# A change to a kernel

A Trainium2 kernel in Tile. Each change is traced through the code before it is run; then its result is given, and at the end why.

## The inputs

From the reference program:

~~~python
D_MODEL = 1024
BATCH = 1
SEQ = 512
DEPTH = 2
MIX_WIDTH = D_MODEL
ATTN_WIDTH = MIX_WIDTH // 2
SSM_WIDTH = MIX_WIDTH - ATTN_WIDTH
DIFF_HEAD_DIM = 64
DIFF_V_DIM = 2 * DIFF_HEAD_DIM
DIFF_N_HEADS = ATTN_WIDTH // DIFF_V_DIM
QK_WIDTH = DIFF_N_HEADS * 2 * DIFF_HEAD_DIM
V_WIDTH = DIFF_N_HEADS * DIFF_V_DIM
Q_BLOCK = 128
ROPE_THETA = 10000.0
SSM_GROUP = 16
SSM_N_GROUPS = SSM_WIDTH // SSM_GROUP
SSM_STATE = 64
DT_MIN = 0.001
DT_MAX = 0.1
IN_WIDTH = 2 * QK_WIDTH + V_WIDTH + SSM_WIDTH
D_FF = 4 * D_MODEL
ALPHA = (2.0 * DEPTH) ** 0.25
BETA = (8.0 * DEPTH) ** -0.25
LN_EPS = 1e-5
RMS_EPS = 1e-5
kernel_name = "hybrid_diffattn_s5_deepnorm"
_drawn_inputs = setup_inputs
def setup_inputs(seed: int = 0) -> dict:
    key = jax.random.key(seed)
    ks = jax.random.split(key, 24)
    f32 = jnp.float32
    nrm = lambda k, shape, s: jax.random.normal(k, shape, f32) * s
    G, P, C = SSM_N_GROUPS, SSM_STATE, SSM_GROUP
    n_idx = jnp.arange(P, dtype=f32)
    return {
        "x": nrm(ks[0], (BATCH, SEQ, D_MODEL), 1.0),
        "w_in": nrm(ks[1], (DEPTH, D_MODEL, IN_WIDTH), D_MODEL ** -0.5),
        "w_out": nrm(ks[2], (DEPTH, MIX_WIDTH, D_MODEL), BETA * MIX_WIDTH ** -0.5),
        "lam_qk": nrm(ks[3], (DEPTH, 4, DIFF_HEAD_DIM), 0.1),
        "subln_g": 1.0 + nrm(ks[4], (DEPTH, DIFF_V_DIM), 0.02),
        "ssm_lam_re": -0.5 + nrm(ks[5], (DEPTH, G, P), 0.01),
        "ssm_lam_im": jnp.pi * n_idx + nrm(ks[6], (DEPTH, G, P), 0.01),
        "ssm_log_dt": jax.random.uniform(ks[7], (DEPTH, G), f32, math.log(DT_MIN), math.log(DT_MAX)),
        "ssm_b_re": nrm(ks[8], (DEPTH, G, P, C), (2.0 * C) ** -0.5),
        "ssm_b_im": nrm(ks[9], (DEPTH, G, P, C), (2.0 * C) ** -0.5),
        "ssm_c_re": nrm(ks[10], (DEPTH, G, C, P), 2.0 ** -0.5),
        "ssm_c_im": nrm(ks[11], (DEPTH, G, C, P), 2.0 ** -0.5),
        "ssm_d": nrm(ks[12], (DEPTH, G, C), 1.0),
        "glu_w": nrm(ks[13], (DEPTH, SSM_WIDTH, SSM_WIDTH), SSM_WIDTH ** -0.5),
        "glu_b": nrm(ks[14], (DEPTH, SSM_WIDTH), 0.01),
        "ln1_g": 1.0 + nrm(ks[15], (DEPTH, D_MODEL), 0.02),
        "ln1_b": nrm(ks[16], (DEPTH, D_MODEL), 0.02),
        "w_ff1": nrm(ks[17], (DEPTH, D_MODEL, D_FF), D_MODEL ** -0.5),
        "w_ff2": nrm(ks[18], (DEPTH, D_FF, D_MODEL), BETA * D_FF ** -0.5),
        "ln2_g": 1.0 + nrm(ks[19], (DEPTH, D_MODEL), 0.02),
        "ln2_b": nrm(ks[20], (DEPTH, D_MODEL), 0.02),
    }
def setup_inputs(seed=0):
    import zlib
    import numpy as np
    out = dict(_drawn_inputs(seed))
    spreads = {}
    factors = {'lam_qk': 5.349,
     'subln_g': 8.0,
     'ssm_lam_re': 200.0,
     'glu_b': 200.0,
     'ssm_lam_im': 37.08,
     'ssm_log_dt': 41.936,
     'ssm_b_re': 49.84,
     'ssm_b_im': 49.368,
     'ssm_c_re': 50.584,
     'ssm_c_im': 50.048,
     'glu_w': 2.767}
    for name, (base, spread) in spreads.items():
        noise = np.random.default_rng([zlib.crc32(name.encode()), seed]).standard_normal(out[name].shape)
        drawn = base * np.exp(spread * noise) if base else spread * noise
        out[name] = __import__('jax').numpy.asarray(drawn.astype(out[name].dtype))
    for name, factor in factors.items():
        out[name] = (out[name] * factor).astype(out[name].dtype)
    return out
~~~

## The kernel

This version passes the check below. Parts that the changes do not touch are left out, as marked.

~~~python
import math
from contextlib import ExitStack, nullcontext
import numpy as np
import concourse.bass as bass
import concourse.tile as tile
from concourse import mybir
from concourse._compat import with_exitstack
F32 = mybir.dt.float32
F32R = mybir.dt.float32r
BF16 = mybir.dt.bfloat16
AF = mybir.ActivationFunctionType
ALU = mybir.AluOpType
AX = mybir.AxisListType
P = 128
D = 1024
SEQ = 512
L = 2
NH = 4
NB = SEQ // P
KD = D // P
T = 4
NP_ = 16
SC = 16
EPS = 1e-5
ALPHA = (2.0 * L) ** 0.25
MAGIC = 12582912.0
INV2PI = 0.15915494309189535
C1 = 6.28125
C2 = 0.0019340515136718750
C3 = 2 * math.pi - C1 - C2
SQ2PI = math.sqrt(2.0 / math.pi)
@with_exitstack
def trunk(ctx, tc, x, xt, w_qkv, w_u, w_glu, w_out, w_ff1, w_ff2, lam_qk, subln, lam_s, bc_s, d_s, glu_b,
          ln, cst, out, dbg=None):
    nc = tc.nc
    PE, V, A, G = nc.tensor, nc.vector, nc.scalar, nc.gpsimd
    PS = bass.MemoryType.PSUM
    const = ctx.enter_context(tc.tile_pool(name="const", bufs=1))
# ... lines 39 to 99 stand in the diff
    V.tensor_tensor(lqp, lqt[:, :, :, 0, :], lqt[:, :, :, 1, :], op=ALU.mult)
    lqs = const.tile([P, L, 2], F32, name="lqs")
    V.tensor_reduce(out=lqs, in_=lqp, axis=AX.X, op=ALU.add)
    lqe = const.tile([P, L, 2], F32, name="lqe")
    A.activation(lqe, lqs, AF.Exp)
    nlam = const.tile([P, L], F32, name="nlam")
    V.tensor_tensor(nlam, lqe[:, :, 1], lqe[:, :, 0], op=ALU.subtract)
    gsub = const.tile([P, L], F32, name="gsub")
    nc.sync.dma_start(out=gsub, in_=subln)
    for l in range(L):
        li = 0.8 - 0.6 * math.exp(-0.3 * l)
        V.tensor_scalar(nlam[:, l:l + 1], nlam[:, l:l + 1], -li, None, op0=ALU.add)
        V.tensor_scalar(gsub[:, l:l + 1], gsub[:, l:l + 1], 1.0 - li, None, op0=ALU.mult)
    hb = const.tile([P, L, NB], F32, name="hb")
    nc.sync.dma_start(out=hb.rearrange("p a b -> p (a b)"), in_=glu_b)
    V.tensor_scalar(hb, hb, 0.5, None, op0=ALU.mult)
    dsk = const.tile([P, NL], F32, name="dsk")
    nc.sync.dma_start(out=dsk, in_=d_s)
    sm = const.tile([P, 3, NL], F32, name="sm")
    nc.sync.dma_start(out=sm.rearrange("p a b -> p (a b)"), in_=lam_s)
    cnt = [0]
    def t32():
        cnt[0] += 1
        return st0.tile([P, NL], F32, tag=f"sp{cnt[0]}", name=f"sp{cnt[0]}", bufs=1)
    def tt(a, b, op, o=None):
        if o is None:
            o = t32()
        V.tensor_tensor(o, a, b, op=op)
        return o
    def stt(a, s, b, op0, op1, o=None):
        if o is None:
            o = t32()
        V.scalar_tensor_tensor(out=o, in0=a, scalar=s, in1=b, op0=op0, op1=op1)
        return o
    def ts(a, s1, op0, s2=None, op1=None, o=None):
        if o is None:
            o = t32()
        if s2 is None:
            V.tensor_scalar(o, a, s1, None, op0=op0)
        else:
            V.tensor_scalar(o, a, s1, s2, op0=op0, op1=op1)
        return o
    def act(a, f, scale=1.0, o=None):
        if o is None:
            o = t32()
        A.activation(o, a, f, scale=scale)
        return o
    lre, lim = sm[:, 0, :], sm[:, 1, :]
    MU, AD, SU = ALU.mult, ALU.add, ALU.subtract
    dt = act(sm[:, 2, :], AF.Exp)
    xx = tt(lre, dt, MU)
    yy = tt(lim, dt, MU)
    ex = act(xx, AF.Exp)
    r4 = const.tile([P, NL], F32, name="r4")
    act(xx, AF.Exp, scale=4.0, o=r4)
    th = act(xx, AF.Tanh, scale=0.5)
    em1 = stt(ex, 1.0, th, AD, MU)
    kk = ts(yy, INV2PI, MU)
    kk = ts(kk, MAGIC, AD)
    kk = ts(kk, -MAGIC, AD)
    rr = stt(kk, -C1, yy, MU, AD)
    rr = stt(kk, -C2, rr, MU, AD)
    rr = stt(kk, -C3, rr, MU, AD)
    sh = act(rr, AF.Sin, scale=0.5)
    sq = act(rr, AF.Sin, scale=0.25)
    cm1 = stt(sh, -2.0, sh, MU, MU)
    cr = ts(cm1, 1.0, AD)
    chh = stt(sq, -2.0, sq, MU, MU)
    chh = ts(chh, 1.0, AD)
    sr = stt(sh, 2.0, chh, MU, MU)
    apr = const.tile([P, NL, T + 1], F32, name="apr")
    api = const.tile([P, NL, T + 1], F32, name="api")
    agr = const.tile([P, NL, T], F32, name="agr")
    agi = const.tile([P, NL, T], F32, name="agi")
# ... lines 174 to 177 left out
    for j in range(2, T + 1):
        p1 = tt(apr[:, :, j - 1], apr[:, :, 1], MU)
        p2 = tt(api[:, :, j - 1], api[:, :, 1], MU)
        tt(p1, p2, SU, apr[:, :, j])
        p1 = tt(apr[:, :, j - 1], api[:, :, 1], MU)
        p2 = tt(api[:, :, j - 1], apr[:, :, 1], MU)
        tt(p1, p2, AD, api[:, :, j])
    for j in range(T):
        V.tensor_copy(agr[:, :, j], apr[:, :, T - 1 - j])
        V.tensor_copy(agi[:, :, j], api[:, :, T - 1 - j])
    mre = tt(em1, cr, MU)
    mre = tt(mre, cm1, AD)
# ... lines 190 to 192 left out
    den = tt(d1, d2, AD)
    inv = t32()
    V.reciprocal(inv, den)
    n1 = tt(mre, lre, MU)
    n2 = tt(mim, lim, MU)
    n1 = tt(n1, n2, AD)
    cfr = const.tile([P, NL], F32, name="cfr")
    cfi = const.tile([P, NL], F32, name="cfi")
# ... lines 201 to 203 left out
    n1 = tt(n1, n2, SU)
    tt(n1, inv, MU, cfi)
    NBS, NST = 8, 16
    bsc = const.tile([P, NL, NBS], F32, name="bsc")
    bss = const.tile([P, NL, NBS], F32, name="bss")
    stc = const.tile([P, NL, NST], F32, name="stc")
    sts = const.tile([P, NL, NST], F32, name="sts")
    def dbl(c, s):
        c2 = stt(s, -2.0, s, MU, MU)
        c2 = ts(c2, 1.0, AD)
        s2 = stt(s, 2.0, c, MU, MU)
        return c2, s2
    ec, es = dbl(cr, sr)
    ec, es = dbl(ec, es)
    for (tc_, ts_, n) in ((bsc, bss, NBS), (stc, sts, NST)):
        V.memset(tc_[:, :, 0:1], 1.0)
        V.memset(ts_[:, :, 0:1], 0.0)
        m = 1
        while m < n:
            w = [P, NL, m]
            ecb = ec.unsqueeze(2).to_broadcast(w)
            esb = es.unsqueeze(2).to_broadcast(w)
            q = [st0.tile([P, NL, NBS], F32, tag=f"q{i}", name=f"q{i}", bufs=1)[:, :, :m] for i in range(4)]
            tt(tc_[:, :, :m], ecb, MU, q[0])
            tt(ts_[:, :, :m], esb, MU, q[1])
            tt(tc_[:, :, :m], esb, MU, q[2])
            tt(ts_[:, :, :m], ecb, MU, q[3])
            tt(q[0], q[1], SU, tc_[:, :, m:2 * m])
            tt(q[2], q[3], AD, ts_[:, :, m:2 * m])
# ... lines 233 to 239 stand in the diff
    for i in range(2):
        hx = big.tile([P, 2, 4, P], F32, name=f"hx{i}")
        mx = big.tile([P, 4, P], F32, name=f"mx{i}")
        for t_ in (hx, mx):
            G.memset(t_, 0.0)
        sets.append((hx, mx))
    bb = {}
    def ssm_layer_params(l):
        w = [P, NP_, SC]
        bt = slot().rearrange("p (r a c) -> p r a c", r=2, a=NP_)
        nc.sync.dma_start(out=bt.rearrange("p r a c -> p (r a c)"), in_=bc_s[l, :, 0:512])
        ct = const.tile([P, 2, NP_, SC], F32, tag="ct", name="ct", bufs=1)
        nc.sync.dma_start(out=ct.rearrange("p r a c -> p (r a c)"), in_=bc_s[l, :, 512:1024])
        bbt = const.tile([P, 2, NP_, SC], F32, tag="bbt", name="bbt", bufs=1)
        ls = slice(l * NP_, (l + 1) * NP_)
        cr_ = cfr[:, ls].unsqueeze(2).to_broadcast(w)
        ci_ = cfi[:, ls].unsqueeze(2).to_broadcast(w)
        q = slot().rearrange("p (r a c) -> p r a c", r=2, a=NP_)
        tt(bt[:, 0], cr_, MU, q[:, 0])
        tt(bt[:, 1], ci_, MU, q[:, 1])
        tt(q[:, 0], q[:, 1], SU, bbt[:, 0])
        tt(bt[:, 0], ci_, MU, q[:, 0])
        tt(bt[:, 1], cr_, MU, q[:, 1])
        tt(q[:, 0], q[:, 1], AD, bbt[:, 1])
        ts(ct[:, 1], -1.0, MU, o=ct[:, 1])
        bb[l] = (bbt[:, 0], bbt[:, 1], ct[:, 0], ct[:, 1])
    pars = {}
    def ssm_pars(l, qd):
        br, bi, c_re, c_in = bb[l]
        hx, mx = sets[qd % 2]
        psl = slice(qd * 4, qd * 4 + 4)
        al = slice(l * NP_ + qd * 4, l * NP_ + qd * 4 + 4)
        w = [P, 4, T, SC]
        def cmul(vr, vi, pr, pi, dst, opr, opi):
            vr = vr[:, psl].unsqueeze(2).to_broadcast(w)
            vi = vi[:, psl].unsqueeze(2).to_broadcast(w)
            pr = pr.unsqueeze(3).to_broadcast(w)
            pi = pi.unsqueeze(3).to_broadcast(w)
            q = []
            for i in range(2):
                q_ = slot().rearrange("p (r a t c) -> p r a t c", r=2, a=4, t=T)
                q += [q_[:, 0], q_[:, 1]]
            tt(vr, pr, MU, q[0])
            tt(vi, pi, MU, q[1])
            tt(vr, pi, MU, q[2])
# ... lines 285 to 317 stand in the diff
        b_s = bss[:, al].unsqueeze(2).to_broadcast(w2)
        s_c = stc[:, al].unsqueeze(3).to_broadcast(w2)
        s_s = sts[:, al].unsqueeze(3).to_broadcast(w2)
        q = slot().rearrange("p (a s b) -> p a s b", a=4, s=NST)
        tv = [t_.rearrange("p a (s b) -> p a s b", s=NST) for t_ in tab]
        tt(b_c, s_c, MU, tv[0])
        tt(b_s, s_s, MU, q)
        tt(tv[0], q, SU, tv[0])
        tt(b_c, s_s, MU, tv[1])
        tt(b_s, s_c, MU, q)
# ... lines 328 to 428 stand in the diff
        tpf = tp.rearrange("p a b -> p (a b)")
        mh, ml = slot(F32R), slot(F32R)
# ... lines 431 to 452 stand in the diff
            for j in range(4):
# ... lines 454 to 460 stand in the diff
        a1, a2 = sw(), sw()
        tt(c_, zr, MU, a1)
        tt(s_, zi, MU, a2)
        tt(a1[:, :, 0:P - 1], a2[:, :, 0:P - 1], SU, xr[:, :, 1:P])
        a3, a4 = sw(), sw()
# ... lines 466 to 517 stand in the diff
        V.bn_aggr(mv, st)
        ve = sb.tile([P, 1], F32, tag="ve", name="ve", bufs=2)
        ts(mv[:, 1:2], EPS, AD, o=ve)
        rt = sb.tile([P, 1], F32, tag="rt", name="rt", bufs=2)
        G.tensor_tensor(rt, ve, mhalf[:, 0:1], op=ALU.pow)
        for i in range(2):
            xh_ = xb[i]
            V.scalar_tensor_tensor(out=xh_, in0=xh_, scalar=mv[:, 0:1], in1=gb[i], op0=SU, op1=MU)
            V.scalar_tensor_tensor(out=xh_, in0=xh_, scalar=rt, in1=gb[2 + i], op0=MU, op1=AD)
            if which == 1:
                dst = out if last else xs[l + 1]
                nc.sync.dma_start(out=dst[b * P:(b + 1) * P, i * 512:(i + 1) * 512], in_=xh_)
        if last:
            return
        for i in range(2):
            tp = ps.tile([P, 4, P], F32, tag="t", name="tp", bufs=2)
            for j in range(4):
                k = 4 * i + j
                PE.transpose(tp[:, j, :], xb[i][:, j * P:(j + 1) * P], ident)
            hs = xTh[:, 4 * i:4 * i + 4, b * P:(b + 1) * P]
            ls_ = xTl[:, 4 * i:4 * i + 4, b * P:(b + 1) * P]
            A.copy(hs, tp)
            V.tensor_tensor(ls_, tp, hs.bitcast(F32), op=SU)
# ... lines 541 to 556 stand in the diff
                evac(half, b, acc)
                if half == 1 and fin is not None:
# ... lines 559 to 581 stand in the diff
        gb1 = ln_gb(l, 0)
        def evac1(half, b, acc):
            xh_ = xbs[b][half]
            stt(xh_, ALPHA, acc, MU, AD, xh_)
            V.bn_stats(sts_[b][:, half, :], xh_)
        nat(mix, lambda half, c: w_out[l, half, c], KORD, evac1, lambda b: lnorm(l, 0, b, xbs[b], sts_[b], gb1))
        gb2 = None
# ... lines 589 to 601 stand in the diff
                A.copy(hT[tI][0], r_)
# ... lines 603 to 608 stand in the diff
                    stt(xh_, ALPHA, acc, MU, AD, xh_)
                else:
                    tt(xh_, acc, AD, xh_)
                if q == 3:
                    V.bn_stats(sts_[b][:, half, :], xh_)
# ... lines 614 to 630 stand in the diff
    o = {}
    x = a["x"].reshape(512, 1024)
    o["x"] = x
    o["xt"] = x.T.reshape(8, 128, 512).transpose(1, 0, 2).reshape(128, 4096)
    w = a["w_in"].reshape(L, 4, 2, 128, 2048)
    q, k, v, u = (w[..., j * 512:(j + 1) * 512].reshape(L, 4, 2, 128, 4, 128) for j in range(4))
    qkv = np.stack([q, k, v], axis=5)
    o["w_qkv"] = qkv.transpose(0, 4, 1, 3, 2, 5, 6).reshape(L, 4, 4, 128, 768)
    o["w_u"] = a["w_in"][:, :, 1536:].reshape(L, 8, 128, 4, 128).transpose(0, 3, 2, 1, 4).reshape(L, 4, 128, 1024)
    g = a["glu_w"].reshape(L, 4, 128, 2, 2, 128)
    o["w_glu"] = g.transpose(0, 3, 2, 4, 1, 5).reshape(L, 2, 128, 1024)
    o["w_out"] = a["w_out"].reshape(L, 4, 2, 128, 2, 512).transpose(0, 4, 1, 3, 2, 5).reshape(L, 2, 4, 128, 1024)
    o["w_ff1"] = a["w_ff1"].reshape(L, 8, 128, 32, 128).transpose(0, 3, 2, 1, 4).reshape(L, 32, 128, 1024)
    o["w_ff2"] = (a["w_ff2"].reshape(L, 4, 4, 2, 128, 2, 512).transpose(0, 1, 5, 2, 4, 3, 6)
                  .reshape(L, 4, 2, 4, 128, 1024))
    o["lam_qk"] = a["lam_qk"].reshape(L * 4 * 64)
    o["subln"] = a["subln_g"].T
    def gp(z):
        return z.reshape(L, 16, 2, 64).transpose(2, 3, 0, 1).reshape(128, L * 16)
    ld = np.broadcast_to(a["ssm_log_dt"][:, :, None], (L, 32, 64))
    o["lam_s"] = np.concatenate([gp(a["ssm_lam_re"]), gp(a["ssm_lam_im"]), gp(ld)], axis=1)
    def bl(z):
        return z.reshape(L, 16, 2, 64, 16).transpose(0, 2, 3, 1, 4).reshape(L, 128, 256)
# ... lines 654 to 660 stand in the diff
                        np.concatenate([a["ln2_g"], a["ln2_b"]], axis=1)], axis=1)
    o["cst"] = _consts()
    return {k: np.ascontiguousarray(v) for k, v in o.items()}
_ORDER = ["x", "xt", "w_qkv", "w_u", "w_glu", "w_out", "w_ff1", "w_ff2", "lam_qk", "subln", "lam_s", "bc_s", "d_s",
          "glu_b", "ln", "cst"]
def kernel(**inputs):
    import concourse.bacc as bacc
    from concourse.bass_utils import run_bass_kernel_spmd
    nc = bacc.Bacc("TRN2", target_bir_lowering=False, num_devices=1)
    lay = _layout(inputs)
    arrays, args = {}, []
    for n in _ORDER:
        a = lay[n]
        arrays[f"in_{n}_dram"] = a
        args.append(nc.dram_tensor(f"in_{n}_dram", a.shape, mybir.dt.from_np(a.dtype), kind="ExternalInput").ap())
    o = nc.dram_tensor("out_0_dram", (512, 1024), F32, kind="ExternalOutput").ap()
    with tile.TileContext(nc) as tc:
        trunk(tc, *args, o)
    r = run_bass_kernel_spmd(nc, [arrays], core_ids=[0])
    return r.results[0]["out_0_dram"].reshape(1, 512, 1024)
~~~

## The check

Each version is built for the chip and then run in the instruction-level simulator with its race detector on. The run must end, and the outputs must be finite and agree with the reference within bounds. A version can fail by a data race, a semaphore race, a deadlock, NaN or inf, wrong values, a read of memory that it has not written, or a refusal by the build. The simulator fills memory that was never written with NaN and refuses most reads of bytes that still belong to an earlier tile. Tile gives a tile its slot at its first write; tiles of one tag take their slots in the order in which the code first writes them, while other ready work may be reordered; a deadlock over slots is found when the kernel is built.

## Change 1, to the kernel above

~~~diff
--- before.py
+++ after.py
@@ -39,61 +39,59 @@
     big = ctx.enter_context(tc.tile_pool(name="big", bufs=1))
     wp = ctx.enter_context(tc.tile_pool(name="wp", bufs=1))
     ps = ctx.enter_context(tc.tile_pool(name="ps", bufs=1, space=PS))
-    WB = 10
-    SLOTS = 44
-    def slot(dt=F32):
-        return sb.tile([P, 512], dt, tag="slot", name="slot", bufs=SLOTS)
+    WB = 5
+    BUFS = {"slot": 25, "xq": 8, "at": 5, "rt": 2, "u": 4}
+    def slot(dt=F32, tag="slot"):
+        return sb.tile([P, 512], dt, tag=tag, name=tag, bufs=BUFS[tag])
     def v4(t_):
         return t_.rearrange("p (a b) -> p a b", a=4)
     def early(n):
         return tc.high_priority(offset=n)
-    def wsplit(src, n, width, k):
+    def wsplit(src, width, k):
         with early(1200):
             raw = wp.tile([P, D], F32, tag="raw", name="raw", bufs=3)
-            nc.sync.dma_start(out=raw[:, :n * width], in_=src)
-        res = []
-        for i in range(n):
-            with early(500):
-                hi = wp.tile([P, 512], F32R, tag="whi", name="whi", bufs=WB)
-                lo = wp.tile([P, 512], F32R, tag="wlo", name="wlo", bufs=WB)
-                r = raw[:, i * width:(i + 1) * width]
-                A.copy(hi[:, :width], r)
-                V.tensor_tensor(lo[:, :width], r, hi[:, :width].bitcast(F32), op=ALU.subtract)
-            for j in range(k):
-                s = slice(j * (width // k), (j + 1) * (width // k))
-                res.append((hi[:, s], lo[:, s]))
-        return res
+            nc.sync.dma_start(out=raw[:, :width], in_=src)
+        with early(500):
+            hi = wp.tile([P, D], F32R, tag="whi", name="whi", bufs=WB)
+            lo = wp.tile([P, D], F32R, tag="wlo", name="wlo", bufs=WB)
+            A.copy(hi[:, :width], raw[:, :width])
+            V.tensor_tensor(lo[:, :width], raw[:, :width], hi[:, :width].bitcast(F32), op=ALU.subtract)
+        n = width // k
+        return [(hi[:, j * n:(j + 1) * n], lo[:, j * n:(j + 1) * n]) for j in range(k)]
     def mm3(o, a, b, first, last):
         PE.matmul(o, a[0], b[0], start=first, stop=False)
         PE.matmul(o, a[0], b[1], start=False, stop=False)
         PE.matmul(o, a[1], b[0], start=False, stop=last)
-    cs = const.tile([P, 528], F32, name="cs")
+    xTh = big.tile([P, KD, SEQ], F32R, name="xTh")
+    xTl = big.tile([P, KD, SEQ], F32R, name="xTl")
+    mix = {}
+    def load_xt():
+        for k in range(KD):
+            r = st0.tile([P, SEQ], F32, tag=f"xr{k}", name=f"xr{k}")
+            nc.sync.dma_start(out=r, in_=xt[:, k * SEQ:(k + 1) * SEQ])
+            A.copy(xTh[:, k, :], r)
+            V.tensor_tensor(xTl[:, k, :], r, xTh[:, k, :].bitcast(F32), op=ALU.subtract)
+    def xblk(b):
+        s = slice(b * P, (b + 1) * P)
+        return [(xTh[:, k, s], xTl[:, k, s]) for k in range(KD)]
+    NL = L * NP_
+    sctx = ExitStack()
+    st0 = sctx.enter_context(tc.tile_pool(name="st0", bufs=1))
+    uw0 = wsplit(w_u[0, 0], 1024, 8)
+    load_xt()
+    cs = const.tile([P, 720], F32, name="cs")
     nc.sync.dma_start(out=cs, in_=cst)
     ident = cs[:, 0:128]
-    mask16 = cs[:, 256:272]
+    mask32 = cs[:, 656:688]
+    gmask = cs[:, 688:720]
     rc = cs[:, 272:400].rearrange("p (b d) -> p b d", b=NB)
-    rs = cs[:, 400:528].rearrange("p (b d) -> p b d", b=NB)
+    rs = cs[:, 400:656].rearrange("p (b h d) -> p b h d", b=NB, h=2)
     identb = const.tile([P, P], BF16, name="identb")
     maskb = const.tile([P, P], BF16, name="maskb")
     V.tensor_copy(identb, ident)
     V.tensor_copy(maskb, cs[:, 128:256])
     mhalf = const.tile([P, NB], F32, name="mhalf")
     V.memset(mhalf, -0.5)
-    xTh = big.tile([P, KD, SEQ], F32R, name="xTh")
-    xTl = big.tile([P, KD, SEQ], F32R, name="xTl")
-    mix = {}
-    for c in range(4):
-        raw = wp.tile([P, D], F32, tag="raw", name="raw", bufs=3)
-        nc.sync.dma_start(out=raw, in_=xt[:, c * D:(c + 1) * D])
-        r = raw.rearrange("p (k s) -> p k s", k=2)
-        A.copy(xTh[:, 2 * c:2 * c + 2, :], r)
-        V.tensor_tensor(xTl[:, 2 * c:2 * c + 2, :], r, xTh[:, 2 * c:2 * c + 2, :].bitcast(F32), op=ALU.subtract)
-    def xblk(b):
-        s = slice(b * P, (b + 1) * P)
-        return [(xTh[:, k, s], xTl[:, k, s]) for k in range(KD)]
-    NL = L * NP_
-    sctx = ExitStack()
-    st0 = sctx.enter_context(tc.tile_pool(name="st0", bufs=1))
     lqt = st0.tile([P, L, 2, 2, 64], F32, name="lqt")
     nc.sync.dma_start(out=lqt.rearrange("p a b c d -> p (a b c d)"), in_=lam_qk.partition_broadcast(P))
     lqp = st0.tile([P, L, 2, 64], F32, tag="lqp", name="lqp", bufs=1)
@@ -233,7 +231,7 @@
             ec, es = dbl(ec, es)
             m *= 2
     sctx.close()
-    sb = ctx.enter_context(tc.tile_pool(name="sb", bufs=2))
+    sb = ctx.enter_context(tc.tile_pool(name="sb", bufs=2, reuse_waits="tile"))
     sets = []
     gx = big.tile([P, 2, 4, P], F32, name="gx")
     G.memset(gx, 0.0)
@@ -285,33 +283,35 @@
             tt(vi, pr, MU, q[3])
             for g2 in range(2):
                 s = slice(g2 * 64, g2 * 64 + 64)
-                o = dst[s, :, :, s].rearrange("p r a (t c) -> p r a t c", t=T)
-                V.tensor_tensor(o[:, 0], q[0][s], q[1][s], op=opr)
-                V.tensor_tensor(o[:, 1], q[3][s], q[2][s], op=opi)
+                o = dst[s].rearrange("p r a (t g c) -> p r a t g c", t=T, g=2)
+                V.tensor_tensor(o[:, 0, :, :, g2, :], q[0][s], q[1][s], op=opr)
+                V.tensor_tensor(o[:, 1, :, :, g2, :], q[3][s], q[2][s], op=opi)
         cmul(br, bi, agr[:, al], agi[:, al], gx, SU, AD)
         cmul(c_re, c_in, apr[:, al, 1:], api[:, al, 1:], hx, AD, SU)
         gt = []
         for r in range(2):
-            tp = ps.tile([P, 4, P], F32, tag="t", name="tp", bufs=2)
+            tp = s5ps()
             for j in range(4):
                 PE.transpose(tp[:, j, :], gx[:, r, j, :], ident)
             gt.append(v4(slot()))
             A.copy(gt[r], tp)
-        kp = ps.tile([P, 4, P], F32, tag="t", name="kp", bufs=2)
+        kp = s5ps()
         for j in range(4):
             o = kp[:, 0, j * SC:(j + 1) * SC]
             PE.matmul(o, gx[:, 0, j, :], c_re[:, qd * 4 + j, :], start=True, stop=False)
             PE.matmul(o, gx[:, 1, j, :], c_in[:, qd * 4 + j, :], start=False, stop=True)
-        dm = sb.tile([P, 4, SC], F32, tag="dm", name="dm", bufs=1)
-        wd = [P, 4, SC]
-        tt(dsk[:, al].unsqueeze(2).to_broadcast(wd), mask16.unsqueeze(1).to_broadcast(wd), MU, dm)
-        ks = sb.tile([P, 4, SC], F32, tag="ks", name="ks", bufs=2)
-        tt(kp[:, 0, 0:64].rearrange("p (a c) -> p a c", a=4), dm, AD, ks)
-        for g2 in range(2):
-            for t in range(T):
-                n = (t + 1) * SC
-                nc.sync.dma_start(out=mx[g2 * 64:g2 * 64 + n, :, g2 * 64 + t * SC:g2 * 64 + (t + 1) * SC],
-                                  in_=ks[g2 * 64 + (T - 1 - t) * SC:g2 * 64 + 64])
+        wd = [P, 4, 2, SC]
+        dm = sb.tile([P, 4, 2 * SC], F32, tag="dm", name="dm", bufs=1)
+        tt(dsk[:, al].unsqueeze(2).to_broadcast([P, 4, 2 * SC]), mask32.unsqueeze(1).to_broadcast([P, 4, 2 * SC]), MU, dm)
+        m3 = mx[:, :, 96:128]
+        V.tensor_tensor(m3.rearrange("p a (g c) -> p a g c", g=2),
+                        kp[:, 0, 0:64].rearrange("p (a c) -> p a c", a=4).unsqueeze(2).to_broadcast(wd),
+                        gmask.rearrange("p (g c) -> p g c", g=2).unsqueeze(1).to_broadcast(wd), op=MU)
+        tt(m3, dm, AD, m3)
+        for t in range(T - 1):
+            for r in range(t + 1):
+                A.copy(mx[r * 32:(r + 1) * 32, :, t * 32:(t + 1) * 32],
+                       mx[(r + 3 - t) * 32:(r + 4 - t) * 32, :, 96:128])
         tab = [v4(slot()) for r in range(2)]
         w2 = [P, 4, NST, NBS]
         b_c = bsc[:, al].unsqueeze(2).to_broadcast(w2)
@@ -328,101 +328,96 @@
         tt(tv[1], q, AD, tv[1])
         pars[l, qd] = (gt, hx, mx, tab)
     qk_t, v_t = {}, {}
-    def qkv(l, h):
+    def qkv_w(l, h):
         w = []
         for c in range(4):
-            w += wsplit(w_qkv[l, h, c], 2, 384, 1)
-        v = v4(slot())
-        qT, kT = slot(), slot()
-        for b in range(NB):
-            acc = ps.tile([P, 512], F32, tag="acc", name="acc", bufs=3)
-            xb_ = xblk(b)
-            for k in range(KD):
-                mm3(acc[:, :384], xb_[k], w[k], k == 0, k == KD - 1)
-            A.copy(v[:, b, :], acc[:, 256:384])
-            wr = [P, 8, 32]
-            src = acc[:, 0:256].rearrange("p (g r) -> p g r", r=32)
-            srv = acc[:, 0:256].rearrange("p (g h r) -> p g h r", h=2, r=32)
-            rt_ = slot()
-            t1 = rt_[:, 0:256].rearrange("p (g r) -> p g r", r=32)
-            t2 = rt_[:, 256:512].rearrange("p (g h r) -> p g h r", h=2, r=32)
-            cb = rc[:, b, :].unsqueeze(1).to_broadcast(wr)
-            sbb = rs[:, b, :].unsqueeze(1).to_broadcast([P, 4, 32])
-            V.tensor_tensor(t1, src, cb, op=MU)
-            V.tensor_tensor(t2[:, :, 0, :], srv[:, :, 1, :], sbb, op=MU)
-            V.tensor_tensor(t2[:, :, 1, :], srv[:, :, 0, :], sbb, op=MU)
-            t1v = t1.rearrange("p (g h) r -> p g h r", h=2)
-            V.tensor_tensor(t1v[:, :, 0, :], t1v[:, :, 0, :], t2[:, :, 0, :], op=SU)
-            V.tensor_tensor(t1v[:, :, 1, :], t1v[:, :, 1, :], t2[:, :, 1, :], op=AD)
-            tp = ps.tile([P, 4, P], F32, tag="t", name="tp", bufs=2)
-            for i, o in ((0, qT), (1, kT)):
-                PE.transpose(tp[:, i, :], rt_[:, i * P:(i + 1) * P], ident)
-                A.copy(o[:, b * P:(b + 1) * P], tp[:, i, :])
-        qk_t[l, h] = (qT, kT)
-        v_t[l, h] = v
+            w += wsplit(w_qkv[l, h, c], 768, 2)
+        v = v4(slot(tag="xq"))
+        qT, kT = slot(tag="xq"), slot(tag="xq")
+        qk_t[l, h] = (qT, kT, v, w)
+    def qkv_b(l, h, b):
+        if b == 0:
+            qkv_w(l, h)
+        qT, kT, v, w = qk_t[l, h]
+        acc = ps.tile([P, 512], F32, tag="acc", name="acc", bufs=2)
+        xb_ = xblk(b)
+        for k in range(KD):
+            mm3(acc[:, :384], xb_[k], w[k], k == 0, k == KD - 1)
+        rt_ = slot(tag="rt")
+        A.copy(rt_[:, 0:256], acc[:, 0:256])
+        A.copy(v[:, b, :], acc[:, 256:384])
+        t1 = rt_[:, 0:256].rearrange("p (g r) -> p g r", r=32)
+        src = rt_[:, 0:256].rearrange("p (g h r) -> p g h r", h=2, r=32)
+        t2 = rt_[:, 256:512].rearrange("p (g h r) -> p g h r", h=2, r=32)
+        cb = rc[:, b, :].unsqueeze(1).to_broadcast([P, 8, 32])
+        for i in range(2):
+            V.tensor_tensor(t2[:, :, i, :], src[:, :, 1 - i, :], rs[:, b, i, :].unsqueeze(1).to_broadcast([P, 4, 32]),
+                            op=MU)
+        V.tensor_tensor(t1, t1, cb, op=MU)
+        V.tensor_tensor(rt_[:, 0:256], rt_[:, 0:256], rt_[:, 256:512], op=AD)
+        tp = ps.tile([P, 4, P], F32, tag="t", name="tp", bufs=2)
+        for i in range(2):
+            PE.transpose(tp[:, i, :], rt_[:, i * P:(i + 1) * P], ident)
+        A.activation(qT[:, b * P:(b + 1) * P], tp[:, 0, :], AF.Copy, scale=0.125)
+        A.copy(kT[:, b * P:(b + 1) * P], tp[:, 1, :])
     u_t = {}
-    def uproj(l, cts):
-        for ct in cts:
-            w = wsplit(w_u[l, ct], 2, 512, 4)
-            acc = ps.tile([P, 512], F32, tag="acc", name="acc", bufs=3)
-            for k in range(KD):
-                mm3(acc, w[k], (xTh[:, k, :], xTl[:, k, :]), k == 0, k == KD - 1)
-            ut = v4(slot())
-            A.copy(ut, acc.rearrange("p (n t) -> p t n", t=T))
-            u = v4(slot())
-            for j in range(4):
-                for g2 in range(2):
-                    s0 = (2 * j + g2) * SC
-                    for t in range(T):
-                        nc.sync.dma_start(out=u[g2 * 64 + t * SC:g2 * 64 + (t + 1) * SC, j, :],
-                                          in_=ut[s0:s0 + SC, t, :])
-            u_t[l, ct] = u
-    def attn(l, h):
-        qT, kT = qk_t.pop((l, h))
-        v = v_t.pop((l, h))
-        o = ps.tile([P, NB, P], F32, tag="o", name="o", bufs=1)
-        r1 = sb.tile([P, NB], F32, tag="r1s", name="r1s", bufs=2)
-        ss = sb.tile([P, NB], F32, tag="ss", name="ss", bufs=2)
-        for b in range(NB):
-            n = (b + 1) * P
-            sc = ps.tile([P, 2, 512], F32, tag="sc", name="sc", bufs=1)
-            for m in range(2):
-                r = slice(64 * m, 64 * m + 64)
-                PE.matmul(sc[:, m, :n], qT[r, b * P:n], kT[r, :n], start=True, stop=False)
-                PE.matmul(sc[:, m, b * P:n], identb, maskb, start=False, stop=True)
-            mxx = sb.tile([P, 2], F32, tag="mxx", name="mxx", bufs=2)
-            V.tensor_reduce(out=mxx, in_=sc[:, :, :n], axis=AX.X, op=ALU.max)
-            nm = sb.tile([P, 2], F32, tag="nm", name="nm", bufs=2)
-            V.tensor_scalar(nm, mxx, -0.125, None, op0=MU)
-            pr = [slot(), slot()]
-            sm_ = sb.tile([P, 2], F32, tag="smx", name="smx", bufs=2)
-            for m in range(2):
-                A.activation(pr[m][:, :n], sc[:, m, :n], AF.Exp, bias=nm[:, m:m + 1], scale=0.125,
-                             accum_out=sm_[:, m:m + 1])
-            ri = sb.tile([P, 2], F32, tag="ri", name="ri", bufs=2)
-            V.reciprocal(ri, sm_)
-            kap = sb.tile([P, 1], F32, tag="kap", name="kap", bufs=2)
-            stt(sm_[:, 0:1], nlam[:, l:l + 1], ri[:, 1:2], MU, MU, kap)
-            V.tensor_copy(r1[:, b:b + 1], ri[:, 0:1])
-            a = pr[0]
-            stt(pr[1][:, :n], kap, pr[0][:, :n], MU, AD, a[:, :n])
-            at = ps.tile([P, 4, P], F32, tag="t", name="at", bufs=2)
-            for j in range(b + 1):
-                PE.transpose(at[:, j, :], a[:, j * P:(j + 1) * P], ident)
-            ats = v4(slot())
-            A.copy(ats[:, :b + 1, :], at[:, :b + 1, :])
-            for j in range(b + 1):
-                PE.matmul(o[:, b, :], ats[:, j, :], v[:, j, :], start=(j == 0), stop=(j == b))
-            jk = sb.tile([P, P], F32, tag="jk", name="jk", bufs=1)
-            A.activation(jk, o[:, b, :], AF.Square, accum_out=ss[:, b:b + 1])
+    def uproj(l, ct):
+        w = uw0 if (l, ct) == (0, 0) else wsplit(w_u[l, ct], 1024, 8)
+        acc = ps.tile([P, 512], F32, tag="acc", name="acc", bufs=2)
+        for k in range(KD):
+            mm3(acc, w[k], (xTh[:, k, :], xTl[:, k, :]), k == 0, k == KD - 1)
+        u = v4(slot(tag="u"))
+        av = acc.rearrange("p (n t) -> p t n", t=T)
+        for j in range(4):
+            for t in range(T):
+                A.copy(u[t * 32:(t + 1) * 32, j, :], av[j * 32:(j + 1) * 32, t, :])
+        u_t[l, ct] = u
+    at_t = {}
+    def attn_u(l, h, b):
+        qT, kT, v, _ = qk_t[l, h]
+        if b == 0:
+            at_t[l, h] = (v4(slot(tag="at")), sb.tile([P, NB, 2], F32, tag="ri", name="ri", bufs=2),
+                          sb.tile([P, NB], F32, tag="ss", name="ss", bufs=2))
+        on, ri, ss = at_t[l, h]
+        n = (b + 1) * P
+        scm = [ps.tile([P, 512], F32, tag="sc", name="sc", bufs=2) for m in range(2)]
+        nm = sb.tile([P, 2], F32, tag="nm", name="nm", bufs=2)
+        for m in range(2):
+            r = slice(64 * m, 64 * m + 64)
+            PE.matmul(scm[m][:, :n], qT[r, b * P:n], kT[r, :n], start=True, stop=False)
+            PE.matmul(scm[m][:, b * P:n], identb, maskb, start=False, stop=True)
+            V.tensor_reduce(out=nm[:, m:m + 1], in_=scm[m][:, :n], axis=AX.X, op=ALU.max, negate=True)
+        pr = [slot(tag="at"), slot(tag="at")]
+        sm_ = sb.tile([P, 2], F32, tag="smx", name="smx", bufs=2)
+        for m in range(2):
+            A.activation(pr[m][:, :n], scm[m][:, :n], AF.Exp, bias=nm[:, m:m + 1], accum_out=sm_[:, m:m + 1])
+        V.reciprocal(ri[:, b, :], sm_)
+        kap = sb.tile([P, 1], F32, tag="kap", name="kap", bufs=2)
+        stt(sm_[:, 0:1], nlam[:, l:l + 1], ri[:, b, 1:2], MU, MU, kap)
+        a = pr[0]
+        stt(pr[1][:, :n], kap, pr[0][:, :n], MU, AD, a[:, :n])
+        at = ps.tile([P, 4, P], F32, tag="t", name="at", bufs=2)
+        for j in range(b + 1):
+            PE.transpose(at[:, j, :], a[:, j * P:(j + 1) * P], ident)
+        ats = v4(slot(tag="at"))
+        A.copy(ats[:, :b + 1, :], at[:, :b + 1, :])
+        o = ps.tile([P, 512], F32, tag="t", name="o", bufs=2)
+        for j in range(b + 1):
+            PE.matmul(o[:, 0:P], ats[:, j, :], v[:, j, :], start=(j == 0), stop=(j == b))
+        A.copy(on[:, b, :], o[:, 0:P])
+        jk = sb.tile([P, P], F32, tag="jk", name="jk", bufs=1)
+        A.activation(jk, o[:, 0:P], AF.Square, accum_out=ss[:, b:b + 1])
+    def attn_fin(l, h):
+        on, ri, ss = at_t.pop((l, h))
         f = [sb.tile([P, NB], F32, tag=f"f{i}", name=f"f{i}", bufs=1) for i in range(5)]
+        r1 = ri[:, :, 0]
         tt(r1, r1, MU, f[0])
         stt(ss, 1.0 / P, f[0], MU, MU, f[1])
         ts(f[1], EPS, AD, o=f[2])
         G.tensor_tensor(f[3], f[2], mhalf, op=ALU.pow)
         tt(f[3], r1, MU, f[4])
-        on = v4(slot())
-        tt(o, f[4].unsqueeze(2).to_broadcast([P, NB, P]), MU, on)
+        for b in range(NB):
+            A.activation(on[:, b, :], on[:, b, :], AF.Copy, scale=f[4][:, b:b + 1])
         tp = ps.tile([P, 4, P], F32, tag="t", name="tp", bufs=2)
         for b in range(NB):
             PE.transpose(tp[:, b, :], on[:, b, :], ident)
@@ -431,22 +426,24 @@
         A.activation(mh, tpf, AF.Copy, scale=gsub[:, l:l + 1])
         stt(tpf, gsub[:, l:l + 1], mh.bitcast(F32), MU, SU, ml)
         mix[h] = (mh, ml)
-    def ssm(l, qd):
+    ssm_s = {}
+    def sw():
+        return v4(slot())
+    def s5ps():
+        return ps.tile([P, 4, P], F32, tag="s5", name="s5", bufs=2)
+    def ssm_a(l, qd):
         gt, hx, mx, tab = pars.pop((l, qd))
         u = u_t.pop((l, qd))
-        sp = ps.tile([P, 2, 512], F32, tag="sc", name="sp", bufs=1)
-        spv = sp.rearrange("p r (a n) -> p r a n", a=4)
+        spv = [s5ps(), s5ps()]
         for j in range(4):
             for r in range(2):
-                PE.matmul(spv[:, r, j, :], gt[r][:, j, :], u[:, j, :], start=True, stop=True)
-        def sw():
-            return v4(slot())
+                PE.matmul(spv[r][:, j, :], gt[r][:, j, :], u[:, j, :], start=True, stop=True)
         c_, s_ = tab
         t1, t2, t3, t4 = sw(), sw(), sw(), sw()
-        tt(c_, spv[:, 0], MU, t1)
-        tt(s_, spv[:, 1], MU, t2)
-        tt(c_, spv[:, 1], MU, t3)
-        tt(s_, spv[:, 0], MU, t4)
+        tt(c_, spv[0], MU, t1)
+        tt(s_, spv[1], MU, t2)
+        tt(c_, spv[1], MU, t3)
+        tt(s_, spv[0], MU, t4)
         tt(t1, t2, AD, t1)
         tt(t3, t4, SU, t3)
         for (src, dst) in ((t1, t2), (t3, t4)):
@@ -454,7 +451,9 @@
                 i = l * NP_ + qd * 4 + j
                 V.tensor_tensor_scan(out=dst[:, j, :], data0=r4[:, i:i + 1].to_broadcast([P, P]),
                                      data1=src[:, j, :], initial=0.0, op0=MU, op1=AD)
-        zr, zi = t2, t4
+        ssm_s[l, qd] = (t2, t4, u, hx, mx, tab)
+    def ssm_b(l, qd):
+        zr, zi, u, hx, mx, (c_, s_) = ssm_s.pop((l, qd))
         xr, xi = sw(), sw()
         V.memset(xr[:, :, 0:1], 0.0)
         V.memset(xi[:, :, 0:1], 0.0)
@@ -466,52 +465,53 @@
         tt(s_, zr, MU, a3)
         tt(c_, zi, MU, a4)
         tt(a3[:, :, 0:P - 1], a4[:, :, 0:P - 1], AD, xi[:, :, 1:P])
-        yp = ps.tile([P, 4, P], F32, tag="t", name="yp", bufs=2)
-        ypv = yp.rearrange("p t (a g c) -> p a g t c", a=4, g=2)
+        ssm_s[l, qd] = (xr, xi, u, hx, mx)
+    def ssm_c(l, qd):
+        xr, xi, u, hx, mx = ssm_s.pop((l, qd))
+        yp = s5ps()
+        ypv = yp.rearrange("p t (a g) -> p a t g", a=4)
         def gtc(t_):
-            return t_.rearrange("p (g t c) -> p g t c", g=2, t=T)
+            return t_.rearrange("p (t g) -> p t g", t=T)
         for j in range(4):
             PE.matmul(ypv[:, j], u[:, j, :], gtc(mx[:, j, :]), start=True, stop=False)
             PE.matmul(ypv[:, j], xr[:, j, :], gtc(hx[:, 0, j, :]), start=False, stop=False)
             PE.matmul(ypv[:, j], xi[:, j, :], gtc(hx[:, 1, j, :]), start=False, stop=True)
         g1, g2 = sw(), sw()
         A.activation(g1, yp, AF.Square)
-        ts(g1, 0.044715, MU, 1.0, AD, o=g1)
-        tt(g1, yp, MU, g2)
-        A.activation(g1, g2, AF.Tanh, scale=SQ2PI)
+        V.scalar_tensor_tensor(out=g2.rearrange("p a b -> p (a b)"), in0=g1.rearrange("p a b -> p (a b)"),
+                               scalar=1.0 / 0.044715, in1=yp.rearrange("p a b -> p (a b)"), op0=AD, op1=MU)
+        A.activation(g1, g2, AF.Tanh, scale=SQ2PI * 0.044715)
         yn = sw()
         V.scalar_tensor_tensor(out=yn.rearrange("p a b -> p (a b)"), in0=g1.rearrange("p a b -> p (a b)"), scalar=1.0,
                                in1=yp.rearrange("p a b -> p (a b)"), op0=AD, op1=MU)
-        tp = ps.tile([P, 4, P], F32, tag="t", name="tp", bufs=2)
+        tp = s5ps()
         for t in range(T):
             PE.transpose(tp[:, t, :], yn[:, t, :], ident)
         tpf = tp.rearrange("p a b -> p (a b)")
         mh, ml = slot(F32R), slot(F32R)
         A.activation(mh, tpf, AF.Copy, scale=0.5)
         stt(tpf, 0.5, mh.bitcast(F32), MU, SU, ml)
-        mix["y", qd] = (mh, ml)
-    def glu(l):
-        s2s = []
-        for c in range(2):
-            w = wsplit(w_glu[l, c], 2, 512, 4)
-            for i in range(2):
-                ct = 2 * c + i
-                acc = ps.tile([P, 512], F32, tag="acc", name="acc", bufs=3)
-                for k in range(4):
-                    mm3(acc, w[4 * i + k], mix["y", k], k == 0, k == 3)
-                t_ = slot()
-                A.activation(t_, acc, AF.Tanh, scale=0.5, bias=hb[:, l, ct:ct + 1])
-                yh, yl = mix["y", ct]
-                y_ = slot()
-                tt(yh.bitcast(F32), yl.bitcast(F32), AD, y_)
-                V.scalar_tensor_tensor(out=y_, in0=t_, scalar=1.0, in1=y_, op0=AD, op1=MU)
-                sv = y_.rearrange("p (t n) -> p t n", t=T)
-                mh, ml = slot(F32R), slot(F32R)
-                hv = mh.rearrange("p (n t) -> p t n", t=T)
-                lv = ml.rearrange("p (n t) -> p t n", t=T)
-                A.activation(hv, sv, AF.Copy, scale=0.5)
-                V.scalar_tensor_tensor(out=lv, in0=sv, scalar=0.5, in1=hv.bitcast(F32), op0=MU, op1=SU)
-                mix[4 + ct] = (mh, ml)
+        y32 = slot(tag="u")
+        A.activation(y32, tpf, AF.Copy, scale=0.5)
+        mix["y", qd] = (mh, ml, y32)
+    glu_wt = {}
+    def glu(l, ct):
+        if ct % 2 == 0:
+            glu_wt[l] = wsplit(w_glu[l, ct // 2], 1024, 8)
+        w = glu_wt[l]
+        acc = ps.tile([P, 512], F32, tag="acc", name="acc", bufs=2)
+        for k in range(4):
+            mm3(acc, w[4 * (ct % 2) + k], mix["y", k], k == 0, k == 3)
+        y_ = slot()
+        A.activation(y_, acc, AF.Tanh, scale=0.5, bias=hb[:, l, ct:ct + 1])
+        V.scalar_tensor_tensor(out=y_, in0=y_, scalar=1.0, in1=mix["y", ct][2], op0=AD, op1=MU)
+        sv = y_.rearrange("p (t n) -> p t n", t=T)
+        mh, ml = slot(F32R), slot(F32R)
+        hv = mh.rearrange("p (n t) -> p t n", t=T)
+        lv = ml.rearrange("p (n t) -> p t n", t=T)
+        A.activation(hv, sv, AF.Copy, scale=0.5)
+        V.scalar_tensor_tensor(out=lv, in0=sv, scalar=0.5, in1=hv.bitcast(F32), op0=MU, op1=SU)
+        mix[4 + ct] = (mh, ml)
     def lnorm(l, which, b, xb, st, gb):
         last = l == L - 1 and which == 1
         mv = sb.tile([P, 2], F32, tag="mv", name="mv", bufs=2)
@@ -541,16 +541,16 @@
     def ln_gb(l, which):
         g = []
         for i in range(4):
-            g.append(slot())
+            g.append(slot(tag="at"))
             nc.sync.dma_start(out=g[i], in_=ln[l, which, i * 512:(i + 1) * 512].partition_broadcast(P))
         return g
     def nat(act_, wfun, korder, evac, fin):
         for half in range(2):
             w = []
             for c in range(4):
-                w += wsplit(wfun(half, c), 2, 512, 1)
+                w += wsplit(wfun(half, c), 1024, 2)
             for b in range(NB):
-                acc = ps.tile([P, 512], F32, tag="acc", name="acc", bufs=3)
+                acc = ps.tile([P, 512], F32, tag="acc", name="acc", bufs=2)
                 for i, k in enumerate(korder):
                     s = slice(b * P, (b + 1) * P)
                     mm3(acc, (act_[k][0][:, s], act_[k][1][:, s]), w[k], i == 0, i == len(korder) - 1)
@@ -559,23 +559,54 @@
                     fin(b)
     dram = ctx.enter_context(tc.tile_pool(name="dram", bufs=1, space=bass.MemoryType.DRAM))
     xs = [x] + [dram.tile([SEQ, D], F32, name=f"xs{l}") for l in range(1, L)]
-    KORD = [0, 1, 2, 3, 4, 5, 6, 7]
+    KORD = [4, 5, 6, 7, 0, 1, 2, 3]
+    NPRE = 1
     for l in range(L):
-        ssm_layer_params(l)
-        qkv(l, 0)
+        def Q(h, b):
+            return lambda: qkv_b(l, h, b)
+        def U(c):
+            return lambda: uproj(l, c)
+        qs = [[Q(h, b) for b in range(NB)] for h in range(NH)]
+        us = [U(c) for c in range(NB)]
+        gs = [(lambda c=c: glu(l, c)) for c in range(4)]
+        back = (us + qs[0] if l == 0 else qs[0] + us) + qs[1] + qs[2] + qs[3] + gs
+        att = [[], [], [], []]
         for h in range(NH):
-            uproj(l, [h])
-            ssm_pars(l, h)
-            attn(l, h)
-            ssm(l, h)
-            if h + 1 < NH:
-                qkv(l, h + 1)
-        glu(l)
+            att[h] = [(lambda h=h, b=b: attn_u(l, h, b)) for b in range(NB)]
+        side = {i: [] for i in range(len(back) + 1)}
+        for h in range(NH):
+            t0 = 8 + 4 * h if (h or l == 0) else 4
+            for b in range(NB):
+                side[min(t0 + b, len(back))].append(att[h][b])
+            side[min(t0 + NB, len(back))].append(lambda h=h: attn_fin(l, h))
+        s5 = []
+        npre = 0 if l == 0 else NPRE
+        for qd in range(4):
+            if qd >= npre:
+                s5.append(lambda qd=qd: ssm_pars(l, qd))
+            s5.append(lambda qd=qd: ssm_a(l, qd))
+            s5.append(lambda qd=qd: ssm_b(l, qd))
+            s5.append(lambda qd=qd: ssm_c(l, qd))
+        first, lastt = (1, 19) if l == 0 else (5, 19)
+        for i, f in enumerate(s5):
+            side[first + (i * (lastt - first + 1)) // len(s5)].append(f)
+        if l == 0:
+            ssm_layer_params(l)
+        for i in range(len(back) + 1):
+            if i < len(back):
+                p0 = tc.cur_priority
+                back[i]()
+                d = tc.cur_priority - p0
+            else:
+                d = 0
+            with early(d):
+                for f in side[i]:
+                    f()
         xbs, sts_ = {}, {}
         for b in range(NB):
             xb = []
             for i in range(2):
-                xb.append(slot())
+                xb.append(slot(tag="xq"))
                 nc.sync.dma_start(out=xb[i], in_=xs[l][b * P:(b + 1) * P, i * 512:(i + 1) * 512])
             xbs[b] = xb
             sts_[b] = sb.tile([P, 2, 6], F32, tag="st", name="st", bufs=8)
@@ -589,13 +620,13 @@
         for q in range(4):
             hT = {}
             for tI in range(8):
-                w = wsplit(w_ff1[l, 8 * q + tI], 2, 512, 4)
-                acc = ps.tile([P, 512], F32, tag="acc", name="acc", bufs=3)
+                w = wsplit(w_ff1[l, 8 * q + tI], 1024, 8)
+                acc = ps.tile([P, 512], F32, tag="acc", name="acc", bufs=2)
                 parts = [slice(0, 256), slice(256, 512)] if (q == 0 and tI < 3) else [slice(0, 512)]
                 for s in parts:
                     for k in range(KD):
                         mm3(acc[:, s], w[k], (xTh[:, k, s], xTl[:, k, s]), k == 0, k == KD - 1)
-                r_ = slot()
+                r_ = slot(tag="rt")
                 hT[tI] = (slot(F32R), slot(F32R))
                 A.activation(r_, acc, AF.Relu)
                 tt(r_, r_, MU, r_)
@@ -603,6 +634,10 @@
                 tt(r_, hT[tI][0].bitcast(F32), SU, hT[tI][1])
             if q == 0:
                 gb2 = ln_gb(l, 1)
+            if q == 1 and l + 1 < L:
+                ssm_layer_params(l + 1)
+                for qd in range(NPRE):
+                    ssm_pars(l + 1, qd)
             def evac2(half, b, acc, q=q):
                 xh_ = xbs[b][half]
                 if q == 0:
@@ -614,17 +649,19 @@
             nat(hT, lambda half, c: w_ff2[l, q, half, c], KORD, evac2,
                 (lambda b: lnorm(l, 1, b, xbs[b], sts_[b], gb2)) if q == 3 else None)
 def _consts():
-    c = np.zeros((128, 528), np.float32)
+    c = np.zeros((128, 720), np.float32)
     c[:, 0:128] = np.eye(128, dtype=np.float32)
     i = np.arange(128)
     c[:, 128:256] = np.where(i[None, :] <= i[:, None], 0.0, -3e38)
-    tt = (i // 16) % 4
-    c[:, 256:272] = ((tt == 3)[:, None] & ((i % 16)[:, None] == np.arange(16)[None, :])).astype(np.float32)
+    j = np.arange(32)
+    c[:, 656:688] = ((i // 32 == 3)[:, None] & ((i % 32)[:, None] == j[None, :])).astype(np.float32)
+    c[:, 688:720] = ((i // 16 % 2)[:, None] == (j // 16)[None, :]).astype(np.float32)
     pos = np.arange(512, dtype=np.float32)
     inv = (np.float32(10000.0) ** (-np.arange(0, 64, 2, dtype=np.float32) / np.float32(64))).astype(np.float32)
     ang = pos[:, None] * inv[None, :]
     c[:, 272:400] = np.cos(ang).reshape(4, 128, 32).transpose(1, 0, 2).reshape(128, 128)
-    c[:, 400:528] = np.sin(ang).reshape(4, 128, 32).transpose(1, 0, 2).reshape(128, 128)
+    sn = np.sin(ang).reshape(4, 128, 32).transpose(1, 0, 2)
+    c[:, 400:656] = np.stack([-sn, sn], axis=2).reshape(128, 256)
     return c
 def _layout(i):
     a = {k: np.asarray(v) for k, v in i.items()}
@@ -654,7 +691,7 @@
     def cl(z):
         return z.reshape(L, 16, 2, 16, 64).transpose(0, 2, 4, 1, 3).reshape(L, 128, 256)
     o["bc_s"] = np.concatenate([bl(a["ssm_b_re"]), bl(a["ssm_b_im"]), cl(a["ssm_c_re"]), cl(a["ssm_c_im"])], axis=2)
-    d = np.broadcast_to(a["ssm_d"].reshape(L, 16, 2, 1, 16), (L, 16, 2, 4, 16))
+    d = np.broadcast_to(a["ssm_d"].reshape(L, 16, 1, 2, 16), (L, 16, 4, 2, 16))
     o["d_s"] = d.transpose(2, 3, 4, 0, 1).reshape(128, L * 16)
     o["glu_b"] = a["glu_b"].reshape(L, 4, 128).transpose(2, 0, 1).reshape(128, L * 4)
     o["ln"] = np.stack([np.concatenate([a["ln1_g"], a["ln1_b"]], axis=1),
~~~

### Trace

1. Hunks in order.
- Tags: `slot` splits into slot 25, xq 8, at 5, rt 2, u 4; `whi`/`wlo` become [P,1024] with 5 bufs; `xr0..7` in `st0`; `uw0` loaded early; `cs` 720 columns.
- `sb` gains `reuse_waits="tile"`.
- `cmul` writes `gx`/`hx` columns as (t g c); `mx` built by V plus ScalarE copies; PSUM tag `s5`.
- `qkv_b`, `uproj`, `attn_u`, `attn_fin`: `acc` 2 bufs, `sc` two one-bank tiles, `o` in tag `t`.
- `ssm` split into a/b/c; GELU refactored; `y32` in tag `u`; `glu` per column tile.
- `ln_gb` in tag `at`; `nat` weights; new issue schedule; `xb` in `xq`; FFN `r_` in `rt`; layer-1 params prefetched.
- Constants and `d_s` layout.

2. Does PSUM fit? acc 2 + t 2 + sc 2 + s5 2 = 8 banks. Every tile is 2 KiB, so all 8 banks are used exactly.

3. Does SBUF grow? Slots: 25+8+5+2+4 = 44, as before. `whi`/`wlo`: 5×4 KiB×2 = 40 KiB, as 10×2 KiB×2 was. `cs` adds 768 B, `dm` 256 B, `ks` (512 B) goes. `xr` adds 16 KiB inside `st0`, closed before `sb` (88 KiB of slots) opens. Net growth is under 1 KiB. The verdict does not rest on what `reuse_waits` does.

4. Are the partition-shifted copies legal? `A.copy(u[t*32:(t+1)*32, j, :], av[j*32:(j+1)*32, t, :])` and the `mx` copies cover 32 partitions starting at 0/32/64/96, one input each. The `mx` sources are columns 96:128, the destinations columns 0:96, so no overlap. The `cmul` writes have both inputs sliced by `[s]`, the same start. `tt(m3, dm, AD, m3)` starts both at 0. The `m3` product has one PSUM input, `kp`.

5. Is the SSM layout consistent? `acc` partition j·32+g·16+c goes to `u` partition t·32+g·16+c. `gx` column (t g c) transposes to the same order. `kp` row (t,g,c) holds G_t·C with `agr[j]=apr[3-j]`; `gmask` keeps output group equal to row group; `mask32` puts D at rows 96..127 on the diagonal, and `d_s` is transposed to (t,g,c). For output t, row r≤t takes row r+3−t: power t−r. t=0: rows 0:32 from 96:128, power 0 plus D. Rows r>t keep the initial memset zeros. `ypv` (a,t,g=32) matches `gtc`. The mapping holds.

6. Arithmetic. RoPE: `t2[0]=x2·(−sin)`, `t2[1]=x1·sin`, then `t1=x·cos`, sum: same rotation. 0.125 moves onto `qT`, an exact scale, with `nm` the negated max. Mask −3e38 plus a score stays finite. GELU: (y²+1/0.044715)·y·0.044715 = y+0.044715y³. At |y| where y³ overflowed, the old form overflowed too. `y32` equals mh+ml to rounding. `KORD` only reorders a sum. `mm3` on the 3-tuple `mix["y",k]` reads items 0 and 1 only.

7. Row tiles in PSUM: m=0 and m=1 score matmuls (rows 0:64, 64:128) go to different tiles of `sc`, hence different banks. The Trainium skill, "PSUM — Partial Sum Buffer", says different row tiles may not write one bank at once. The K=64 score matmul and the `identb` matmul share a bank in the old code and the new, as one group in one instruction order; the diff adds no new pairing.

8. Schedule. `back` has 24 entries. Layer 0: us 0–3, qs0 4–7, qs1 8–11, qs2 12–15, qs3 16–19, glu 20–23. `attn_u(h,b)` at 8+4h+b follows its qkv. s5 item i at 1+⌊19i/16⌋: ssm_a(0)@2, c(0)@4, c(1)@9, c(2)@14, c(3)@18, all before glu@20. Layer 1: 15 items at 5+i; a(0)@5 after us0@4, a(1)@9, c(3)@19. Python lookups all succeed.

9. Tag `u`, 4 slots. Order in layer 0: u0,u1,u2,u3,y0,y1,y2,y3. y0 needs a free slot: u0's last reader is the `yp` matmul of c(0), ahead of `y32`. Likewise y1 after u1, through y3 after u3. Layer 1's u0 waits on glu(0) of layer 0, long done. Layer 1: us 4–7, c(0)@7 after us3. No cycle.

10. Tag `xq`, 8 slots. First writes per head: v, qT, kT. Heads 0,1 take 6; head 2 takes v, qT, and kT2 needs a head-0 release, last read at `attn_u(0,3)`@11, before qs2@12. Head 3@16 needs three: two left from head 0, one from head 1, done @15. In layer 1 head 0 attends at 4–7, earlier still. The eight `xb` then need head 3 finished, which depends on none of them. Layer 1's v0 waits on `xb` freed by the last `lnorm`, which also writes `xT`.

11. Tag `at`, 5 slots. `attn_u`: pr0, pr1, ats, on = 4. At side[12], the list holds `attn_fin(0)` first (appended during h=0), then `attn_u(1,0)`, so `on0` is released. Layer 1 likewise. `gb1` takes 4; `gb2` needs 4 after `lnorm(0)` frees `gb1`, independent of `gb2`. The count stays within 5.

12. Tag `t`, 2 slots: `at` is read by the `ats` copy before `o` is needed; `tp` is short-lived. Tag `s5`: `spv` holds both, freed by four V products needing t1..t4 slots; `yp` then `tp` fit in 2.

13. Weights, 5 bufs. `uw0` plus us1..3, each freed by its own matmuls; qkv and `nat` hold 4 at once. After `wsplit`, `whi` for `uw0` is read only by uproj(0,0), which needs `xT` alone. Enough.

14. Tag `slot`, 25. Layer 0, c(3)@18: mix0,1 (4), y0..2 (6), xr/xi (2), g1,g2,yn (3), mh/ml (2) = 17. b(3): 4+6+tab 2+z 2+xr/xi 2+a 4 = 20. pars(3)@15: mix0 2, y 6, four cmul slots, gt 2, tab 2, q 1 = 17. glu: y mh/ml 8 stay live until glu(3)'s matmuls. glu(3)@23: y 8, mix0..2 6, mix4..6 6 = 20, plus `y_`, mh, ml = 23. The y tiles free on the matmuls, and fin(3)@24 adds 2. FFN q=1: hT 16, `bt`/`q` 2 transient, then pars: gt 2, tab 2, q 1 = 21; the persistent 4 plus 16 in q=2,3 give 20. Layer 1 begins with those 4. Every peak is at most 25.

15. Reuse of `gx`, `hx`, `mx`: pars(2) overwrites sets[0] after c(0) in code order (@10 vs @4; layer 1 @11 vs @7). The prefetch follows c(2) of layer 0. `ct`/`bbt` (1 buf) are rewritten after pars(0,3). These are ordinary tracked tiles. Removed DMAs carried no manual waits.

16. Weighing. No certain fault appears. Slot counts, PSUM banks and layouts close. Remaining risks are a scheduler slot deadlock under the priority offsets and the unfamiliar `reuse_waits` and `negate` arguments. The riskiest new access is the partition-shifted ScalarE copy into `u`, closed by the 32-aligned slices in `A.copy(u[t * 32:(t + 1) * 32, j, :], av[j * 32:(j + 1) * 32, t, :])`. The forecast is a pass.

Verdict before the run: it passes the check (chance of passing: 62 in 100).

### Result

The version passed the check.

## Why change 1 passed

A near version failed with a data race:

~~~text
PsumBankConflict: PSUM bank conflict (core 0): PE WRITE(sc_1054) and the earlier PE WRITE(sc_1054) both use PSUM bank 6, partitions 0-31, and nothing orders them: the earlier instruction is PE instruction #262 and engine PE is only synchronized with PE instructions through #233. PSUM collision: two Tensor Engine matmuls from different row tiles (stationary operands at SBUF partitions 0 and 64, tiling mode 64x128) write the same PSUM bank quadrant (partitions 0-127 and 0-127) without ordering. The PE array runs different row tiles of one tiling mode concurrently; on trn2 this is NRT error 1004 (PSUM_COLLISION) at 4 or more fp32 columns per matmul and silently wrong sums at 1-2 columns.
[cut]
~~~

From that version to this one (the hunks that bear on the fault; 4 others are left out):

~~~diff
--- before.py
+++ after.py
@@ -379,9 +381,5 @@
         on, ri, ss = at_t[l, h]
         n = (b + 1) * P
-        if b < 2:
-            sc = ps.tile([P, 2, 256], F32, tag="sc", name="sc", bufs=2)
-            scm = [sc[:, 0, :], sc[:, 1, :]]
-        else:
-            scm = [ps.tile([P, 512], F32, tag="sc", name="sc", bufs=2) for m in range(2)]
+        scm = [ps.tile([P, 512], F32, tag="sc", name="sc", bufs=2) for m in range(2)]
         nm = sb.tile([P, 2], F32, tag="nm", name="nm", bufs=2)
         for m in range(2):
@@ -389,8 +387,5 @@
             PE.matmul(scm[m][:, :n], qT[r, b * P:n], kT[r, :n], start=True, stop=False)
             PE.matmul(scm[m][:, b * P:n], identb, maskb, start=False, stop=True)
-            if b >= 2:
-                V.tensor_reduce(out=nm[:, m:m + 1], in_=scm[m][:, :n], axis=AX.X, op=ALU.max, negate=True)
-        if b < 2:
-            V.tensor_reduce(out=nm, in_=sc[:, :, :n], axis=AX.X, op=ALU.max, negate=True)
+            V.tensor_reduce(out=nm[:, m:m + 1], in_=scm[m][:, :n], axis=AX.X, op=ALU.max, negate=True)
         pr = [slot(tag="at"), slot(tag="at")]
         sm_ = sb.tile([P, 2], F32, tag="smx", name="smx", bufs=2)
~~~

The riskiest place is the pair of score matmuls in `attn_u`. With `r = slice(64 * m, 64 * m + 64)`, `qT[r, b * P:n]` starts at SBUF partition 0 for m=0 and at 64 for m=1, so these are two row tiles, and both write PSUM partitions 0-127.

The near version packed both outputs into `ps.tile([P, 2, 256], F32, tag="sc", ...)` for `b < 2`. That is 2 × 256 × 4 = 2048 bytes, one bank. Its message names this pair: two PE writes to `sc_1054` in bank 6, stationary operands at partitions 0 and 64, tiling mode 64x128, unordered.

The deciding rule comes from the message and from the Trainium skill, "PSUM — Partial Sum Buffer", which agree: different row tiles of one tiling mode must not write the same PSUM bank quadrant at the same time, and software must keep them apart.

This version holds through `scm = [ps.tile([P, 512], F32, tag="sc", name="sc", bufs=2) for m in range(2)]`. Each tile fills a whole bank. Both stay live until the `AF.Exp` reads, so they take the two `sc` slots. The original kernel was protected by `[P, 2, 512]`, where each `sc[:, m, :n]` had its own bank. The simulator pass settles nothing about the chip; a chip run is not run.

The trace in hindsight. Step 7 decided it: the two row tiles write different `sc` tiles, hence different banks.

Step 15 is right in "@10 vs @4": `ssm_pars(0, 2)` is item 8, at 1+⌊152/16⌋ = 10, which holds, but "layer 1 @11 vs @7" should read @12, since item 7 lands at 5+7. The order still holds.

Step 14's pars(3) count omits mix1 correctly, since that head finishes at 16.

Step 6 is false in "the old form overflowed too": y³ overflows from |y| near 7e12, while the old 0.044715·y³ overflows only from near 2e13. Between the two only the new form overflows, and the pass shows no harm from it.

The result settles, for the build and simulator only, the doubts on slot deadlock, `reuse_waits` and `negate`.

To carry over. When a change repacks the PSUM outputs of matmuls whose stationary operands start at different SBUF partitions (0 and 64 here), count the tile's bytes per partition. Check that no two row tiles of one tiling mode write the same quadrant of one 2 KiB bank without ordering.
